# A change to a kernel

A Trainium2 kernel in Tile. Each change is traced through the code before it is run; then its result is given, and at the end why.

## The inputs

From the reference program:

~~~python
D_MODEL = 1024
BATCH = 1
SEQ = 256
DEPTH = 2
CTX_LEN = 256
GRID_W = 64
N_MIXERS = 4
Q_BLOCK = 128
ROPE_THETA = 10000.0
NORM_EPS = 1e-6
N_MOD = 9
D_FF = 2816
NEG_INF = -1e30
DA_QK_DIM = 64
DA_HEADS = D_MODEL // (2 * DA_QK_DIM)
DA_V_DIM = 2 * DA_QK_DIM
DA_QKV = 2 * DA_HEADS * 2 * DA_QK_DIM + DA_HEADS * DA_V_DIM
GA_HEAD_DIM = 128
GA_HEADS = D_MODEL // GA_HEAD_DIM
GA_KV_HEADS = 2
MLA_HEADS = 16
MLA_Q_RANK = 256
MLA_KV_RANK = 128
MLA_NOPE_DIM = 64
MLA_ROPE_DIM = 32
MLA_V_DIM = 64
SWA_HEAD_DIM = 64
SWA_HEADS = D_MODEL // SWA_HEAD_DIM
SWA_KV_HEADS = 2
WINDOW = 128
BAND = Q_BLOCK + 2 * WINDOW
DEPTH_2 = 1
HEAD_DIM = 64
DSA_GROUPS = ((128, 1), (512, 4), (2048, 16))
DSA_HEADS_PER_GROUP = 4
DSA_HEADS = DSA_HEADS_PER_GROUP * len(DSA_GROUPS)
MOBA_HEADS = 8
MOBA_BLOCK = 256
MOBA_TOPK = 3
MOBA_Q_CHUNK = 64
D_FF_2 = ((8 * D_MODEL // 3 + 127) // 128) * 128
DSA_WIDTH = DSA_HEADS * HEAD_DIM
MOBA_WIDTH = MOBA_HEADS * HEAD_DIM
EPS = 1e-6
NEG = -1e30
def setup_inputs(seed=0):
    out = dict(first_inputs(seed))
    for name, value in second_inputs(seed + 1).items():
        if name != "x":
            out[name + "_2"] = value
    return out
def setup_inputs(seed=0):
    import zlib
    import numpy as np
    out = dict(_drawn_inputs(seed))
    spreads = {}
    factors = {'da_subln': 4.321,
     'ga_q_norm': 8.0,
     'ga_k_norm': 8.0,
     'norm_ffn1_2': 8.0,
     'norm_mix_2': 8.0,
     'norm_ffn2_2': 23.447,
     'norm_final_2': 8.123}
    for name, (base, spread) in spreads.items():
        noise = np.random.default_rng([zlib.crc32(name.encode()), seed]).standard_normal(out[name].shape)
        drawn = base * np.exp(spread * noise) if base else spread * noise
        out[name] = __import__('jax').numpy.asarray(drawn.astype(out[name].dtype))
    for name, factor in factors.items():
        out[name] = (out[name] * factor).astype(out[name].dtype)
    return out
~~~

## The kernel

This version passes the check below. Parts that the changes do not touch are left out, as marked.

~~~python
from contextlib import ExitStack
import concourse.bass as bass
import concourse.tile as tile
from concourse import mybir
from concourse._compat import with_exitstack
F32 = mybir.dt.float32
F32R = mybir.dt.float32r
AF = mybir.ActivationFunctionType
ALU = mybir.AluOpType
AX = mybir.AxisListType
P = 128
D = 1024
KB = D // P
S = 256
DFF = 2816
# ... lines 16 to 35 stand in the diff
    pass
class Order:
    def __init__(self):
        self.todo = []
    def add(self, due, fn):
        self.todo.append((due, len(self.todo), fn))
# ... lines 42 to 44 left out
    def issue(self):
        for _, _, fn in sorted(self.todo, key=lambda x: x[:2]):
            fn()
class Kern:
    def __init__(self, ctx, tc, a):
        self.tc = tc
        self.nc = tc.nc
        self.a = a
        ep = lambda **kw: ctx.enter_context(tc.tile_pool(**kw))
        self.cp = ep(name="cp", bufs=1)
        self.rawp = ep(name="rawp", bufs=N_RAW)
        self.wsp = ep(name="wsp", bufs=N_WS)
        self.scrp = ep(name="scrp", bufs=N_SCR)
        self.sm = ep(name="sm", bufs=8)
        self.ar = ep(name="ar", bufs=N_ARENA)
        self.psp = ep(name="psp", bufs=8, space=bass.MemoryType.PSUM)
        self.dp = ep(name="dp", bufs=1, space=bass.MemoryType.DRAM)
        self.n = 0
        self.grow = {}
        self.rows_due = []
    def nm(self, s):
        self.n += 1
        return f"{s}{self.n}"
    def ps(self):
        return self.psp.tile([P, 512], F32, tag="ps", name=self.nm("ps"))
    def unit(self, shape, dt=F32):
        return self.ar.tile(shape, dt, tag="u", name=self.nm("u"))
    def scr(self, shape):
# ... lines 73 to 80 stand in the diff
    def split_scaled(self, hi, lo, src, scale):
        self.nc.scalar.activation(hi, src, AF.Copy, scale=scale)
        self.nc.vector.scalar_tensor_tensor(lo, src, scale, hi.bitcast(F32), ALU.mult, ALU.subtract)
    def mm3(self, out, lhi, llo, rhi, rlo, start, stop):
        mm = self.nc.tensor.matmul
        mm(out, lhi, rhi, start=start, stop=False)
        mm(out, lhi, rlo, start=False, stop=False)
        mm(out, llo, rhi, start=False, stop=stop)
    def wdma(self, src, shape):
        raw = self.rawp.tile(shape, F32, tag="raw", name=self.nm("raw"))
        self.nc.sync.dma_start(raw, src)
        return raw
    def wsplit(self, raw, arena=False):
        shape = raw.shape
        if arena:
            hi, lo = self.unit(shape, F32R), self.unit(shape, F32R)
        else:
            hi = self.wsp.tile(shape, F32R, tag="ws", name=self.nm("wh"))
            lo = self.wsp.tile(shape, F32R, tag="ws", name=self.nm("wl"))
        self.split(hi, lo, raw)
        return hi, lo
    def wload(self, src, shape, arena=False):
        return self.wsplit(self.wdma(src, shape), arena)
    def wdma256(self, w, c0):
        return [
            self.wdma(w[512 * x:512 * x + 512, c0:c0 + 256].rearrange("(k p) c -> p k c", p=P), [P, 4, 256])
            for x in range(2)
        ]
    def wcols(self, w, c0, nk=KB):
        return self.wload(w[:, c0:c0 + P].rearrange("(k p) c -> p k c", p=P), [P, nk, P])
    def wrows(self, w, k, arena=False):
        return self.wload(w[k * P:(k + 1) * P, :], [P, D], arena)
    def wpair(self, w, kp, c0, n=512, arena=False):
        return self.wload(
            w[kp * 256:(kp + 1) * 256, c0:c0 + n].rearrange("(k p) c -> p k c", p=P), [P, 2, n], arena
        )
    def setup(self):
        nc, a, cp = self.nc, self.a, self.cp
        self.ident = cp.tile([P, P], F32, name="ident")
        nc.sync.dma_start(self.ident, a["k_ident"])
        self.junk = cp.tile([P, 512], mybir.dt.bfloat16, name="junk")
        self.mhalf = cp.tile([P, 1], F32, name="mhalf")
# ... lines 123 to 126 left out
        pt = self.ps()
        nc.tensor.transpose(pt[:, 0:16], cc, self.ident[0:16, 0:16])
        self.sc = cp.tile([P, KB, 32], F32, name="sc")
        nc.vector.memset(self.sc, 0.0)
        nc.scalar.activation(
            self.sc[:, :, 0:2], pt[:, 0:16].rearrange("p (s k) -> p k s", s=2), AF.Silu
        )
        self.adab = [self.cols(a["ada_b"][0].rearrange("(k p) -> k p", p=P), 72, "adab0")]
        self.ng = self.cols(a["norm_g"].rearrange("l n (k p) -> (l n k) p", p=P), 96, "ng")
        self.mods = [cp.tile([P, 72, 2], F32, name=f"mods{i}") for i in range(2)]
# ... lines 137 to 142 stand in the diff
        nc, a, cp = self.nc, self.a, self.cp
        self.adab.append(self.cols(a["ada_b"][1].rearrange("(k p) -> k p", p=P), 72, "adab1"))
        n2 = self.scr([24, P])
        for i, nme in enumerate(("norm_ffn1_2", "norm_mix_2", "norm_ffn2_2")):
            nc.scalar.dma_start(n2[8 * i:8 * i + 8, :], a[nme].rearrange("b (k p) -> (b k) p", p=P))
        self.n2 = self.cols(None, 24, "n2c", rows=n2)
    def cols(self, src, n, name, rows=None):
        nc = self.nc
        if rows is None:
            rows = self.scr([n, P])
            nc.scalar.dma_start(rows, src)
        pt = self.ps()
        nc.tensor.transpose(pt[:, 0:n], rows, self.ident[0:n, 0:n])
# ... lines 156 to 168 stand in the diff
                    for h in range(ng // 2)]
            for g in range(ng):
                nc.tensor.matmul(
                    pm[32 * g:32 * g + 32, :], self.sc[:, k, :], raws[g // 2][:, g % 2 * 512:g % 2 * 512 + 512],
                    start=k == 0, stop=k == KB - 1,
                )
            yield
        np_ = 32 * ng
        ms = self.scr([P, 512])
        nc.scalar.activation(ms[0:np_, :], pm[0:np_, :], AF.Copy)
        yield
        pt = self.ps().rearrange("p (b c) -> p b c", c=P)
# ... lines 181 to 188 stand in the diff
                self.adab[i][:, c0:c0 + n].rearrange("p (g b) -> p g b", b=4), ALU.add)
        for j in range(3):
            if 3 * j + 1 in (2 * gi, 2 * gi + 1):
                self.mod_a(i, j)
            if 3 * j + 2 in (2 * gi, 2 * gi + 1):
                self.mod_g(i, j)
                self.rows_due.append((i, j))
    def fill(self, n=1):
        while n and self.pending:
            if next(self.pending[0], self) is self:
                self.pending.pop(0)
            else:
                n -= 1
    def mod_a(self, i, j):
        for s in range(2):
            m = 3 * j + 1
            self.nc.vector.scalar_tensor_tensor(
                self.amod[i][:, j, s, :], self.mods[i][:, m * 8:m * 8 + 8, s], 1.0,
                self.ng[:, (6 * i + 2 * j) * 8:(6 * i + 2 * j) * 8 + 8], ALU.add, ALU.mult,
            )
    def mod_g(self, i, j):
        for s in range(2):
            m = 3 * j + 2
            self.nc.vector.scalar_tensor_tensor(
                self.gmod[i][:, j, s, :], self.mods[i][:, m * 8:m * 8 + 8, s],
                1.0 if j == 1 else 0.5,
                self.ng[:, (6 * i + 2 * j + 1) * 8:(6 * i + 2 * j + 1) * 8 + 8], ALU.mult, ALU.mult,
            )
    def gate_rows(self):
        nc = self.nc
        for i, j in self.rows_due:
            pt = self.ps()
            nc.tensor.transpose(pt[0:16, 0:P], self.gmod[i][:, j, :, :].rearrange("p s k -> p (s k)"), self.ident)
            rows = self.scr([16, P])
            nc.vector.tensor_copy(rows, pt[0:16, 0:P])
            self.grow[i, j] = self.dp.tile([2, D], F32, name=f"grow{i}{j}")
            nc.sync.dma_start(self.grow[i, j].rearrange("s (k p) -> (s k) p", p=P), rows)
        self.rows_due = []
    def spread(self, row):
        g = self.unit([P, D])
        self.nc.sync.dma_start(g, row.to_broadcast([P, D]))
# ... lines 230 to 240 left out
    def rstd_of(self, ss, n, width):
        nc = self.nc
        v = self.small(width)
        nc.vector.tensor_scalar(v, ss, 1.0 / n, EPS, ALU.mult, ALU.add)
        r = self.small(width)
        nc.gpsimd.tensor_tensor(r, v, self.mhalf[:, 0:1].to_broadcast([P, width]), ALU.pow)
        return r
    def gated(self, h, y, g, half):
        nc = self.nc
        st = Rec()
        st.yg = []
        def products(k):
            if k == 0:
                st.ss = self.small(2)
            t = self.scr([P, 512])
            nc.vector.tensor_tensor(t, y[k], g[:, k * 512:(k + 1) * 512], ALU.mult)
            self.half_squares(y[k], st.ss[:, k:k + 1])
            st.yg.append(t)
        def stat():
            st.r = self.rstd(st.ss)
        def add():
            for k in range(2):
                sl = slice(k * 512, (k + 1) * 512)
                nc.vector.scalar_tensor_tensor(h[:, sl], st.yg[k], st.r, h[:, sl], ALU.mult, ALU.add)
        return [(-half, lambda: products(0)), (0.0, lambda: products(1)), (TUNE['gs'], stat), (TUNE['ga'], add)], TUNE['gt'], 0.6
    def plain(self, h, y, half, w=0.5):
        def add(k):
            sl = slice(k * 512, (k + 1) * 512)
            self.nc.vector.scalar_tensor_tensor(h[:, sl], y[k], w, h[:, sl], ALU.mult, ALU.add)
        return [(-half, lambda: add(0)), (0.0, lambda: add(1))], TUNE['pt'], half
    def begin(self, lT, nk, nt, w, tail):
        c = Rec()
        c.lT, c.nk, c.nt, c.w, c.tail = lT, nk, nt, w, tail
        c.y = [None] * nt
        c.ws = {}
        c.done = set()
        return c
# ... lines 278 to 280 left out
    def piece(self, c, t, ks, halves=(0, 1)):
        if c.y[t] is None:
            c.y[t] = [self.ps(), self.ps()]
        for hf in halves:
            sl = slice(hf * 512, (hf + 1) * 512)
            for k in ks:
                hi, lo = c.ws[k]
# ... lines 288 to 294 stand in the diff
                self.load_rows(c, (k0, k0 + 1))
# ... lines 296 to 301 stand in the diff
        step = 0.216 * 6 * tail
        for t in range(nt):
            for hf in range(2):
                for n in range(0, tail, TUNE['fine']):
                    o.add(step * (t + hf / 2 + n / tail / 2),
                          lambda t=t, hf=hf, n=n: self.piece(c, t, ks[n:n + TUNE['fine']], (hf,)))
        done = []
        for t in range(nt):
            steps, took, half = residual(t, c.y[t], step / 2)
            o.steps(step * (t + 1) + 0.2, steps)
            done.append((step * (t + 1) + 0.2 + took, half))
        nxt.enter(o, done, step * nt)
        o.issue()
    def to_features(self, out_hi, out_lo, src, nb, scale=1.0):
        pt = self.ps().rearrange("p (b t) -> p b t", t=P)
# ... lines 317 to 319 left out
    def transposed_probs(self, pT, p, t, nk):
        pt = self.ps().rearrange("p (b t) -> p b t", t=P)
# ... lines 322 to 325 left out
    def pipeline(self, items, stages, lags):
        for step in range(len(items) + max(x for x in lags if x is not None)):
            for fn, lag in zip(stages, lags):
                if lag is None:
                    fn(step)
                elif 0 <= step - lag < len(items):
                    fn(items[step - lag])
class Phase:
    T = S
    def __init__(self, k):
        self.k = k
        self.nc = k.nc
        self.a = k.a
        self.nt = self.T // P
# ... lines 340 to 343 left out
    def stats(self, t, half=0.0):
        k, h = self.k, self.h[t]
        st = Rec()
        def squares(hf):
            if hf == 0:
                st.ss = k.small(2)
            k.half_squares(h[:, hf * 512:(hf + 1) * 512], st.ss[:, hf:hf + 1])
        def rstd():
            st.r = k.rstd(st.ss)
        def rows():
            self.xn[t] = k.unit([P, D])
# ... lines 355 to 358 left out
    def turn(self, tiles, blocks):
# ... lines 360 to 367 left out
        c0 = tiles[0] * P
        for q, b in enumerate(blocks):
            hi, lo = self.xT.at(0, b, c0, c0 + w), self.xT.at(1, b, c0, c0 + w)
            if B is None:
                k.split_scaled(hi, lo, pt[:, q, :], A[:, b:b + 1])
            else:
                f = k.scr([P, w])
                nc.scalar.activation(f, pt[:, q, :], AF.Identity, scale=A[:, b:b + 1], bias=B[:, b:b + 1])
                nc.vector.tensor_copy(hi, f)
                nc.vector.tensor_tensor(lo, f, hi.bitcast(F32), ALU.subtract)
    def enter(self, o, done, t_end):
        self.xT = self.k.asplit(KB, self.T)
        self.xn = [None] * self.nt
        ready = []
        for t in range(self.nt):
# ... lines 383 to 385 left out
        self.go = max(t_end, ready[self.nt // 2 - 1] + (TUNE['t0'] + 3 * TUNE['tsp'] + 0.1 if self.T == 512 else TUNE['th'] + .1))
        self.ready = ready
        if self.T == 512:
            for s in range(2):
                for kk in range(4):
                    o.add(ready[2 * s + 1] + TUNE[('t0', 't1')[s]] + TUNE['tsp'] * kk,
                          lambda s=s, kk=kk: self.turn((2 * s, 2 * s + 1), (2 * kk, 2 * kk + 1)))
        else:
            for t in range(2):
                for kk in range(2):
                    o.add(ready[t] + TUNE['th'] * kk, lambda t=t, kk=kk: self.turn((t,), range(4 * kk, 4 * kk + 4)))
# ... lines 397 to 399 left out
    def columns(self, p, w, t0, t1):
        hi, lo = w
        for b in range(KB):
            self.k.mm3(p[:, t0:t1], hi[:, b, :], lo[:, b, :],
                       self.xT.at(0, b, t0, t1), self.xT.at(1, b, t0, t1), b == 0, b == KB - 1)
    def tokens(self, pp, w, kp, tiles, n=512):
        hi, lo = w
        for t in tiles:
            for q in range(2):
                b = 2 * kp + q
                self.k.mm3(pp[t][:, 0:n], self.xT.at(0, b, t * P, (t + 1) * P), self.xT.at(1, b, t * P, (t + 1) * P),
                           hi[:, q, :], lo[:, q, :], b == 0, b == KB - 1)
class Modulated(Phase):
    def __init__(self, k, i, j):
        self.i, self.j = i, j
        super().__init__(k)
    def scale(self, s):
        return self.k.amod[self.i][:, self.j, s, :]
    def bias(self, s):
        m = 3 * self.j
        return self.k.mods[self.i][:, m * 8:m * 8 + 8, s]
    def gates(self):
        self.k.gate_rows()
        self.g = [self.k.spread(self.k.grow[self.i, self.j][s:s + 1, :]) for s in range(self.nout // 2)]
# ... lines 424 to 429 stand in the diff
        self.w[q] = [k.wsplit(x) for x in k.wdma256(w, c0 + jp * 256)]
        self.p[q] = [k.ps(), k.ps()]
    def lead(self, o, t_end):
        if self.T == S:
            return self.lead_tokens(o, t_end)
        k = self.k
        self.begun = S
        self.w = [None, None]
        self.p = [[None, None] for _ in range(2)]
        def dma(q):
            if q == 0:
                self.raw = [None, None]
            w, c0 = (self.wg, self.wu)[q]
            self.raw[q] = k.wdma256(w, c0)
        def split(q):
            self.w[q] = [k.wsplit(x) for x in self.raw[q]]
            self.p[q] = [k.ps(), k.ps()]
        for q in range(2):
            o.add(t_end + TUNE['wd'] + q, lambda q=q: dma(q))
            o.add(t_end + TUNE['wx'] + 4 * q, lambda q=q: split(q))
            for c in range(2):
                o.add(self.go + 5.2 * q + 2.6 * c, lambda q=q, c=c: self.half(q, c, 0, S))
    def lead_tokens(self, o, t_end):
        k = self.k
        self.w, self.p = [None, None], [[None, None] for _ in range(2)]
        self.tw, raw, self.tok = {}, {}, {}
        parts = [(0, 0), (0, 1), (1, 0)]
        def dma(jp, q):
            w, c0 = (self.wg, self.wu)[q]
            raw[jp, q] = k.wdma256(w, c0 + jp * 256)
        def split(jp, q):
            self.tw[jp, q] = [k.wsplit(x, arena=jp > 0) for x in raw[jp, q]]
        for n, (jp, q) in enumerate(parts):
            o.add(t_end + TUNE['ld'] + TUNE['lsp'] * n, lambda jp=jp, q=q: dma(jp, q))
            o.add(t_end + TUNE['ld'] + 1 + TUNE['lsp'] * n, lambda jp=jp, q=q: split(jp, q))
            for t in range(2):
                at = (self.go, self.ready[1] + TUNE['th'] + .1)[t]
                o.add(at + 2.6 * n, lambda jp=jp, q=q, t=t: self.token_half(jp, q, t))
    def token_half(self, jp, q, t):
        if q == 0:
            self.tok[jp, t] = self.k.ps()
        p = self.tok[jp, t][:, 256 * q:256 * q + 256]
        for b in range(KB):
            hi, lo = self.tw[jp, q][b // 4]
            self.k.mm3(p, self.xT.at(0, b, t * P, (t + 1) * P), self.xT.at(1, b, t * P, (t + 1) * P),
                       hi[:, b % 4, :], lo[:, b % 4, :], b == 0, b == KB - 1)
    def token_post(self, jp, t):
        k, nc = self.k, self.nc
        p = self.tok[jp, t]
        sg, hf = k.scr([P, 256]), k.scr([P, 256])
        nc.scalar.activation(sg, p[:, 0:256], AF.Silu)
        nc.vector.tensor_tensor(hf, sg, p[:, 256:512], ALU.mult)
        def turn():
            u, b0, sl = 2 * jp // 4, 2 * jp % 4, slice(t * P, (t + 1) * P)
            k.to_features(self.hT.hi[u][:, b0:b0 + 2, sl], self.hT.lo[u][:, b0:b0 + 2, sl], hf, 2)
        return turn
    def half(self, q, c, t0, t1):
        p = self.p[q][c]
        for b in range(KB):
            hi, lo = self.w[q][b // 4]
            cc = slice(c * P, (c + 1) * P)
            self.k.mm3(p[:, t0:t1], hi[:, b % 4, cc], lo[:, b % 4, cc],
                       self.xT.at(0, b, t0, t1), self.xT.at(1, b, t0, t1), b == 0, b == KB - 1)
    def post(self, j, pg, pu):
        k, T = self.k, self.T
        sg = k.scr([P, T])
        self.nc.scalar.activation(sg, pg[:, 0:T], AF.Silu)
        hf = k.scr([P, T])
        self.nc.vector.tensor_tensor(hf, sg, pu[:, 0:T], ALU.mult)
        k.split(self.hT.at(0, j), self.hT.at(1, j), hf)
# ... lines 500 to 506 stand in the diff
            first = 2
            self.begun = 0
            (w, c0) = self.wu
            self.tw[1, 1] = [k.wsplit(x) for x in k.wdma256(w, c0 + 256)]
            self.next_pair(0, first)
# ... lines 512 to 518 left out
            for t in range(2):
                late.append(self.token_post(1, t))
        for jp in range(first, NJ // 2):
            t0 = self.begun if jp == 0 else 0
            for q in range(2):
                p = self.p[q]
# ... lines 525 to 532 stand in the diff
                        self.post(2 * jp + c, pg[c], p[c])
# ... lines 534 to 543 stand in the diff
        self.T = T
        super().__init__(k, i, j)
        self.nout = self.nt
        w = self.a["ffn_w_in"][i, j // 2]
        self.wg, self.wu, self.wd = (w, 0), (w, DFF), self.a["ffn_w_out"][i, j // 2]
class FirstFfn(ModFfn):
    fills = 1
    def start(self):
        nc, k, a = self.nc, self.k, self.a
        self.begun = self.T
        self.xT = k.asplit(KB, self.T)
        self.xn = [None] * 4
        self.p = [[k.ps() for _ in range(2)] for _ in range(2)]
        self.w = [[None, None], [None, None]]
        self.h = [k.unit([P, D]) for _ in range(4)]
# ... lines 559 to 562 left out
        def dma_mod(b):
            mod.append([
                k.wdma(a["ada_w"][0, :, q * D + b * P:q * D + (b + 1) * P].rearrange("(k p) c -> p k c", p=P),
                       [P, KB, P]) for q in range(2)])
        def dma_w(x):
            w[x] = [k.wdma(src[512 * x:512 * x + 512, c0:c0 + 256].rearrange("(k p) c -> p k c", p=P), [P, 4, 256])
                    for src, c0 in (self.wg, self.wu)]
# ... lines 570 to 572 left out
        def mod_products(b):
            pm = k.ps()
            for kk in range(KB):
                for q in range(2):
                    g = 32 * (2 * (kk % 2) + q)
                    nc.tensor.matmul(pm[g:g + 32, 0:P], k.sc[:, kk, :], mod[b][q][:, kk, :],
                                     start=kk < 2, stop=kk >= KB - 2)
            ms = k.scr([P, P])
            nc.scalar.activation(ms, pm[:, 0:P], AF.Copy)
            return pm, ms
        def mod_columns(b, pm, ms):
            pc = pm[:, 256:260].rearrange("p (q s) -> p q s", q=2)
            nc.tensor.matmul(pc, ms, k.sel, start=True, stop=True)
            mv = k.mods[0].rearrange("p (m k) s -> p m k s", k=KB)[:, 0:2, b, :]
            bv = k.adab[0].rearrange("p (m k) -> p m k", k=KB)[:, 0:2, b:b + 1]
            nc.vector.tensor_tensor(mv, pc, bv.to_broadcast([P, 2, 2]), ALU.add)
            nc.vector.scalar_tensor_tensor(k.amod[0][:, 0, :, b], k.mods[0][:, KB + b, :], 1.0,
                                           k.ng[:, b:b + 1].to_broadcast([P, 2]), ALU.add, ALU.mult)
        def turn_in(b):
            pt = k.ps()
# ... lines 593 to 595 left out
        def modulate(b, pt):
# ... lines 597 to 601 left out
            hi, lo = self.xT.at(0, b), self.xT.at(1, b)
            nc.vector.tensor_copy(hi, f)
            nc.vector.tensor_tensor(lo, f, hi.bitcast(F32), ALU.subtract)
        def products(b, q):
            for c in range(2):
                hi, lo = self.w[q][b // 4]
# ... lines 608 to 620 left out
        for b in range(KB + 1):
            if b < KB:
                pm, ms = mod_products(b)
                nt = turn_in(b)
# ... lines 625 to 639 left out
class PlainFfn(Ffn, Phase):
    fills = 0
    def __init__(self, k, n, wg, wu, wd):
        super().__init__(k)
        self.n = n
        self.wg, self.wu, self.wd = (wg, 0), (wu, 0), wd
# ... lines 646 to 648 left out
    def residual(self, t, y, half):
        return self.k.plain(self.h[t], y, half)
class DiffAttention(Modulated):
    T = 512
# ... lines 653 to 689 left out
    def rope_in(self, r):
# ... lines 691 to 694 left out
        sc = 0.125 if r.part == 0 else 1.0
        k.split_scaled(r.dst[:, 0, S:512], r.dst[:, 1, S:512], r.p[:, S:512], sc)
    def rope_out(self, r):
# ... lines 698 to 703 left out
        sc = 0.125 if r.part == 0 else 1.0
        k.split_scaled(r.dst[:, 0, 0:S], r.dst[:, 1, 0:S], f, sc)
    def body(self, nxt):
# ... lines 707 to 752 left out
        def scores(it):
# ... lines 754 to 760 left out
            nm, den, r = k.small(2), k.small(2), k.small(2)
            for sb in range(2):
                pr = slice(64 * sb, 64 * sb + 64)
                sc = k.ps()
                tq, tk = slice(t * P, (t + 1) * P), slice(g.k0 * P, 512)
                k.mm3(sc[:, 0:w], q[pr, 0, tq], q[pr, 1, tq], kk[pr, 0, tk], kk[pr, 1, tk], True, True)
                nc.vector.tensor_reduce(nm[:, sb:sb + 1], sc[:, 0:w], AX.X, ALU.max, negate=True)
                nc.scalar.activation(e[:, sb, 0:w], sc[:, 0:w], AF.Exp,
                                     bias=nm[:, sb:sb + 1], accum_out=den[:, sb:sb + 1])
# ... lines 770 to 772 left out
            nc.vector.scalar_tensor_tensor(x, den[:, 0:1], self.nlam, r[:, 1:2], ALU.mult, ALU.mult)
            it.pm = k.scr([P, 512])
            nc.vector.scalar_tensor_tensor(it.pm[:, 0:w], e[:, 1, 0:w], x, e[:, 0, 0:w], ALU.mult, ALU.add)
        def turn(it):
            g = it.g
            if it.tt == 0:
                g.pT = [k.unit([P, 4, S], F32R) for _ in range(2)]
            k.transposed_probs(g.pT, it.pm, it.tt, g.nk)
        def values(it):
# ... lines 782 to 784 left out
            g.po = k.ps()
# ... lines 786 to 792 left out
        def square_sums(it):
# ... lines 794 to 800 left out
            nc.vector.tensor_tensor(v1, g.po[:, S:S + 2], g.r0, ALU.mult)
            nc.vector.tensor_tensor(v1, v1, g.r0, ALU.mult)
            rs = k.rstd_of(v1, P, 2)
            g.rs = k.small(2)
            nc.vector.tensor_tensor(g.rs, rs, g.r0, ALU.mult)
        def outs(it):
# ... lines 807 to 813 left out
                                    g.rs[:, tt:tt + 1].to_broadcast([P, P]), k.ident)
            nc.vector.tensor_tensor(of, of, g.po[:, S:2 * S], ALU.mult)
            c = slice(g.s * S, (g.s + 1) * S)
            k.split(self.oT.at(0, g.h)[:, c], self.oT.at(1, g.h)[:, c], of)
        def between(step):
            if late:
# ... lines 820 to 826 stand in the diff
        ahead = [[] for _ in range(48)]
        for n, kk in enumerate(TUNE["dw"]):
            ahead[kk].append(lambda n=n: k.load_rows(c, (n,)))
        ahead[TUNE["dg"]].append(self.gates)
# ... lines 831 to 837 stand in the diff
        nxt.h = h
        k.contract(c, self.residual, nxt)
class GroupedAttention(Modulated):
    T = 512
    nout = 2
    def lead(self, o, t_end):
        k = self.k
        self.w = self.a["ga_w_in"][0]
        self.pq = [[None] * 2 for _ in range(2)]
        self.rope_tables(o, t_end)
        def piece(kp):
            if kp == 0:
                self.pq[0] = [k.ps() for _ in range(2)]
# ... lines 851 to 857 left out
    def rope_tables(self, o, t_end):
        nc, k, a = self.nc, self.k, self.a
        def load():
            self.rt = k.unit([P, 2, 2, P])
            nc.sync.dma_start(self.rt, a["k_rope128"])
            self.gn = k.unit([P, 2, P])
            nc.sync.dma_start(self.gn[:, 0, :], a["ga_q_norm"].to_broadcast([P, P]))
            nc.sync.dma_start(self.gn[:, 1, :], a["ga_k_norm"].to_broadcast([P, P]))
        def fold():
            rt, gn = self.rt, self.gn
            self.tabs = tabs = k.unit([P, 2, 2, 2, P])
            sw = lambda x: x.rearrange("p (e two) -> p e two", two=2)
            for qk in range(2):
                for t in range(2):
                    nc.vector.tensor_tensor(tabs[:, qk, t, 0, :], rt[:, t, 0, :], gn[:, qk, :], ALU.mult)
                    for par in range(2):
                        nc.vector.tensor_tensor(
                            sw(tabs[:, qk, t, 1, :])[:, :, par], sw(rt[:, t, 1, :])[:, :, par],
                            sw(gn[:, qk, :])[:, :, 1 - par], ALU.mult)
        self.fold = fold
        o.add(t_end - 8, load)
    def rope(self, dst, src, tabs, nh):
        nc, k = self.nc, self.k
        cs, sn = tabs
        t1, t2 = k.scr([P, nh * P]), k.scr([P, nh * P])
        v = lambda x: x.rearrange("p (h d) -> p h d", d=P)
        nc.vector.tensor_tensor(v(t1), v(src), cs[:, None, :].to_broadcast([P, nh, P]), ALU.mult)
        sw = lambda x: x.rearrange("p (h e two) -> p h e two", two=2, e=P // 2)
        s4 = sn.rearrange("p (e two) -> p e two", two=2)
        for par in range(2):
            nc.vector.tensor_tensor(
                sw(t2)[:, :, :, par], sw(src)[:, :, :, 1 - par],
                s4[:, None, :, par].to_broadcast([P, nh, P // 2]), ALU.mult,
            )
        nc.vector.tensor_tensor(dst, t1, t2, ALU.add)
    def heads(self, p, t, qk, nh):
# ... lines 894 to 904 left out
        else:
            nc.vector.tensor_tensor(tok.rearrange("p (h d) -> p h d", d=P), xn.rearrange("p (h d) -> p h d", d=P),
                                    self.gn[:, 1:2, :].to_broadcast([P, nh, P]), ALU.mult)
        return tok
    def body(self, nxt):
        nc, k, a = self.nc, self.k, self.a
        qT = k.asplit(8, S)
        kT = k.asplit(2, 512)
        v = [k.unit([P, 4, S], F32R) for _ in range(2)]
        def q_heads(c, t):
            tok = self.heads(self.pq[c][t], t, 0, 4)
            sl = slice(t * P, (t + 1) * P)
            return lambda: k.to_features(qT.hi[c][:, :, sl], qT.lo[c][:, :, sl], tok, 4, GA_SCALE)
        def k_heads(pp, t):
            tok = self.heads(pp[t], t, 1, 2)
            sl = slice(t * P, (t + 1) * P)
            return lambda: k.to_features(kT.hi[0][:, :, sl], kT.lo[0][:, :, sl], tok, 2)
# ... lines 922 to 926 left out
        for t in range(4):
            pk.append(k.ps())
# ... lines 929 to 936 left out
        self.pq[1] = [None, None]
        wq = [k.wpair(self.w, kp, 512) for kp in range(4)]
        self.pq[1][0] = k.ps()
        for kp in range(4):
            self.tokens(self.pq[1], wq[kp], kp, (0,))
            if kp in (1, 3) and todo:
# ... lines 943 to 949 stand in the diff
            if kp == 0:
                self.pq[1][1] = k.ps()
                turns[0] = q_heads(1, 0)
            self.tokens(self.pq[1], wq[kp], kp, (1,))
            if kp == 3:
                turns[1] = q_heads(1, 1)
        for kp in range(4):
            more[TUNE["gp"][kp]].append(lambda kp=kp: late_piece(kp))
        more[TUNE["q0"]].append(lambda: turns[0]())
        more[TUNE["q1"]].append(lambda: turns[1]())
        oT = k.asplit(8, S)
        c = k.begin(oT, 8, 2, a["ga_w_out"][0], 6)
        for step, fn in zip(TUNE["gw"], (lambda: k.load_rows(c, (0, 1)), self.gates,
                                         lambda: k.piece(c, 0, (0, 1)), lambda: k.piece(c, 1, (0, 1)))):
            more[step].append(fn)
# ... lines 965 to 972 left out
        def scores(it):
            g, t = it.g, it.t
            sc = k.ps()
            k.mm3(sc, qT.at(0, g.x, t * P, (t + 1) * P), qT.at(1, g.x, t * P, (t + 1) * P),
                  kT.at(0, g.kv), kT.at(1, g.kv), True, True)
            nm, den, r = k.small(1), k.small(1), k.small(1)
            nc.vector.tensor_reduce(nm, sc, AX.X, ALU.max, negate=True)
            it.e = k.unit([P, 512])
            nc.scalar.activation(it.e, sc, AF.Exp, bias=nm, accum_out=den)
            nc.vector.reciprocal(r, den)
            if t == 0:
                nc.scalar.activation(it.e, it.e, AF.Copy, scale=r)
            else:
                nc.vector.tensor_scalar(it.e, it.e, r, None, ALU.mult)
# ... lines 987 to 994 stand in the diff
                g.pT = [k.unit([P, 4, S], F32R) for _ in range(2)]
            k.transposed_probs(g.pT, it.e, it.t, 4)
        def values(it):
            g = it.g
            if it.t == 0:
                return
            po = k.ps()
            for b in range(4):
                k.mm3(po[:, 0:S], v[0][:, b, g.kv * P:(g.kv + 1) * P], v[1][:, b, g.kv * P:(g.kv + 1) * P],
# ... lines 1004 to 1010 stand in the diff
    def scale(self, s):
        return self.k.n2[:, 8:16]
    def residual(self, t, y, half):
        return self.k.plain(self.h[t], y, half, 0.5)
    def project(self, c0):
        p = self.k.ps()
        self.columns(p, self.k.wcols(self.w, c0), 0, S)
        return p[:, 0:S]
    def lead(self, o, t_end):
# ... lines 1020 to 1023 left out
        def load_pats():
            self.pats = [k.unit([P, 2, 2, S]) for _ in range(2)]
# ... lines 1026 to 1029 left out
        def values(t, kp):
            if kp == 0:
                self.pv[t] = k.ps()
            self.tokens(self.pv, wv[kp], kp, (t,))
        for kp in range(4):
            o.add(t_end + TUNE['hd'] + 2.6 * kp, lambda kp=kp: load(kp))
            for t in range(2):
                at = (self.go, self.ready[1] + TUNE['th'] + .1)[t]
                o.add(at + 1.3 * kp, lambda t=t, kp=kp: values(t, kp))
        o.add(t_end, load_pats)
    def attend(self, jobs, each):
        nc, k = self.nc, self.k
        items = []
        for oT, ob, heads in jobs:
            j = Rec()
            j.dst = (oT.at(0, ob), oT.at(1, ob))
            for hi, grp in enumerate(heads):
                hd = Rec()
                hd.j, hd.grp, hd.first, hd.last = j, grp, hi == 0, hi == len(heads) - 1
# ... lines 1049 to 1052 left out
        def scores(it):
            grp, t = it.hd.grp, it.t
            wd = (t + 1) * P
            it.e = e = k.unit([P, len(grp), S])
            for g, (qT, kT, pb, base, pat, slope, v) in enumerate(grp):
                pr = slice(base, base + 64)
                sc = k.ps()
                k.mm3(sc[:, 0:wd], qT.at(0, pb, t * P, (t + 1) * P)[pr, :], qT.at(1, pb, t * P, (t + 1) * P)[pr, :],
                      kT.at(0, pb, 0, wd)[pr, :], kT.at(1, pb, 0, wd)[pr, :], True, True)
                nc.vector.scalar_tensor_tensor(e[:, g, 0:wd], self.pats[pat // 2][:, pat % 2, t, 0:wd], slope,
                                               sc[:, 0:wd], ALU.mult, ALU.add)
            nm, den, r = k.small(1), k.small(1), k.small(1)
# ... lines 1065 to 1080 left out
        def values(it):
# ... lines 1082 to 1087 left out
            ng = len(hd.grp)
# ... lines 1089 to 1096 left out
    def body(self, nxt):
# ... lines 1098 to 1146 left out
        def up(wsrc, nk, y, x):
            hi, lo = k.wcols(wsrc, x * P, nk)
# ... lines 1149 to 1154 left out
        def gated_b(x):
            th = k.scr([P, S])
# ... lines 1157 to 1181 left out
        def merge(x):
            p = k.ps()
            hi, lo = wa[x // 4]
            cc = slice(x % 4 * P, (x % 4 + 1) * P)
            for b in range(2):
                k.mm3(p[:, 0:S], hi[:, b, cc], lo[:, b, cc], ya.at(0, b), ya.at(1, b), b == 0, b == 1)
            f = k.scr([P, S])
            nc.vector.scalar_tensor_tensor(f, ta[x // 4][:, x % 4, :], 1.0, p[:, 0:S], ALU.add, ALU.mult)
# ... lines 1190 to 1195 left out
        for t in range(2):
            h[t] = k.unit([P, D])
            nc.sync.dma_start(h[t], hd[t])
        nxt.h = h
        k.contract(c, self.residual, nxt)
class Final(Phase):
    def enter(self, o, done, t_end):
        nc, k, a = self.nc, self.k, self.a
        def load():
            self.g = k.unit([P, D])
            nc.sync.dma_start(self.g, a["norm_final_2"].rearrange("(b d) -> b d", b=1).to_broadcast([P, D]))
        o.add(t_end - 8, load)
        for t in range(2):
            st = Rec()
            def squares(hf, t=t, st=st):
                if hf == 0:
                    st.ss = k.small(2)
                k.half_squares(self.h[t][:, hf * 512:(hf + 1) * 512], st.ss[:, hf:hf + 1])
            def store(t=t, st=st):
                r = k.rstd(st.ss)
                x = k.unit([P, D])
                for hf in range(2):
                    sl = slice(hf * 512, (hf + 1) * 512)
                    nc.vector.scalar_tensor_tensor(x[:, sl], self.h[t][:, sl], r, self.g[:, sl], ALU.mult, ALU.mult)
# ... lines 1220 to 1222 left out
    def body(self, nxt):
        pass
def run(k):
    nc, a = k.nc, k.a
    k.setup()
    f0 = FirstFfn(k, 0, 0, 512)
    phases = [
        f0, DiffAttention(k, 0, 1), ModFfn(k, 0, 2, 512),
        ModFfn(k, 1, 0, 512), GroupedAttention(k, 1, 1), ModFfn(k, 1, 2, S),
        PlainFfn(k, 0, a["ffn1_gate_2"][0], a["ffn1_up_2"][0], a["ffn1_down_2"][0]),
        HybridMixer(k),
        PlainFfn(k, 2, a["ffn2_gate_2"][0], a["ffn2_up_2"][0], a["ffn2_down_2"][0]),
        Final(k),
# ... lines 1236 to 1249 stand in the diff
    run(Kern(ctx, tc, a))
def constants():
    import numpy as np
    f4 = np.float32
    def rope(rot, by_features=False):
        rows = S // 64
# ... lines 1256 to 1263 left out
        if by_features:
            swap = np.zeros((P, S), f4)
            swap[np.arange(P), np.arange(P) ^ 1] = 1.0
            return np.ascontiguousarray(
                np.stack([np.tile(cs.T, (2, 1)), np.tile(sn.T, (2, 1)), swap], axis=1))
# ... lines 1269 to 1310 left out
~~~

## The check

Each version is built for the chip and then run in the instruction-level simulator with its race detector on. The run must end, and the outputs must be finite and agree with the reference within bounds. A version can fail by a data race, a semaphore race, a deadlock, NaN or inf, wrong values, a read of memory that it has not written, or a refusal by the build. The simulator fills memory that was never written with NaN and refuses most reads of bytes that still belong to an earlier tile. Tile gives a tile its slot at its first write; tiles of one tag take their slots in the order in which the code first writes them, while other ready work may be reordered; a deadlock over slots is found when the kernel is built.

## Change 1, to the kernel above

~~~diff
--- before.py
+++ after.py
@@ -16,20 +16,27 @@
 NJ = DFF // P
 EPS = 1e-6
 GA_SCALE = 128.0 ** -0.5
-TUNE = dict(nda=4, fe=0, gs=1.6, ga=2.6, gt=3.9, sr=1.0, sw=1.8, st=2.8, t0=1.2, t1=0.0, tsp=0.6, go5=3.1, th=0.9, go2=1.9,
+TUNE = dict(cf=2, nda=4, fe=0, gs=1.6, ga=2.6, gt=3.9, sr=1.0, sw=1.8, st=2.8, t0=1.2, t1=0.0, tsp=0.6, go5=3.1, th=0.9, go2=1.9,
             pt=0.8, wd=-10, wx=-5, ld=-15, lsp=2.6, fine=2, gf=2, gp=[0, 1, 2, 3], q0=4, q1=7, gl=3, gv=6, gw=[12, 14, 19, 20], dl=[1, 2, 3, 4], dw=[23, 24, 25, 26], dp=[28, 30, 32, 33, 34, 35], dg=32, ds=1.13, hl=[1, 2], hx=20, hd=-13)
 N_RAW = 5
 N_WS = 8
 N_SCR = 6
 N_ARENA = 34
 class Split:
-    def __init__(self, pool, tag, name, nblk, width):
+    def __init__(self, pool, tag, name, nblk, width, lazy=False):
         self.width = width
         self.kpu = 1024 // width
         n = -(-nblk // self.kpu)
-        self.hi = [pool.tile([P, self.kpu, width], F32R, tag=tag, name=f"{name}_h{i}") for i in range(n)]
-        self.lo = [pool.tile([P, self.kpu, width], F32R, tag=tag, name=f"{name}_l{i}") for i in range(n)]
+        self.hi, self.lo = [None] * n, [None] * n
+        self.new = lambda c: pool.tile([P, self.kpu, width], F32R, tag=tag, name=f"{name}_{c}")
+        if not lazy:
+            for u in range(n):
+                self.make(u)
+    def make(self, u):
+        self.hi[u], self.lo[u] = self.new(f"h{u}"), self.new(f"l{u}")
     def at(self, which, k, c0=0, c1=None):
+        if self.hi[k // self.kpu] is None:
+            self.make(k // self.kpu)
         u = (self.hi if which == 0 else self.lo)[k // self.kpu]
         return u[:, k % self.kpu, c0:(self.width if c1 is None else c1)]
 class Rec:
@@ -73,8 +80,8 @@
         return self.scrp.tile(shape, F32, tag="scr", name=self.nm("scr"))
     def small(self, n):
         return self.sm.tile([P, n], F32, tag=f"sm{n}", name=self.nm("sm"))
-    def asplit(self, nblk, width):
-        return Split(self.ar, "u", self.nm("s"), nblk, width)
+    def asplit(self, nblk, width, lazy=False):
+        return Split(self.ar, "u", self.nm("s"), nblk, width, lazy)
     def split(self, hi, lo, src):
         self.nc.scalar.activation(hi, src, AF.Copy)
         self.nc.vector.tensor_tensor(lo, src, hi.bitcast(F32), ALU.subtract)
@@ -137,6 +144,10 @@
         self.amod = [cp.tile([P, 3, 2, KB], F32, name=f"amod{i}") for i in range(2)]
         self.gmod = [cp.tile([P, 3, 2, KB], F32, name=f"gmod{i}") for i in range(2)]
         self.sel = cp.tile([P, 2, 2], F32, name="sel")
+        self.ones = cp.tile([P, 2, 32], F32, name="ones")
+        nc.vector.memset(self.ones, 0.0)
+        for s in range(2):
+            nc.vector.memset(self.ones[:, s, s:s + 1], 1.0)
         iv = self.ident.rearrange("p (h q r) -> p h q r", h=2, q=2)
         nc.vector.tensor_tensor(self.sel, iv[:, 0, :, 0:2], iv[:, 1, :, 0:2], ALU.add)
     def setup_late(self):
@@ -156,13 +167,35 @@
         t = self.cp.tile([P, n], F32, name=name)
         nc.vector.tensor_copy(t, pt[:, 0:n])
         return t
-    def ada_group(self, i, gi):
+    def ada_group(self, i, gi, vector=False):
         nc = self.nc
         w = self.a["ada_w"][i]
         ng = 4 if gi < 4 else 2
-        pm = self.ps()
-        for k in range(KB):
-            c0 = gi * 2048
+        c0 = gi * 2048
+        if vector:
+            acc = [[self.unit([P, D]) for _ in range(ng // 2)] for _ in range(2)]
+            for k in range(KB):
+                if k == 2:
+                    self.gate_rows()
+                for h in range(ng // 2):
+                    raw = self.wdma(w[k * P:(k + 1) * P, c0 + h * 1024:c0 + h * 1024 + 1024], [P, D])
+                    for s in range(2):
+                        x = self.sc[:, k, s:s + 1]
+                        if k == 0:
+                            nc.vector.tensor_scalar(acc[s][h], raw, x, None, ALU.mult)
+                        else:
+                            nc.vector.scalar_tensor_tensor(acc[s][h], raw, x, acc[s][h], ALU.mult, ALU.add)
+                    yield
+            pm = self.ps()
+            for s in range(2):
+                for g in range(ng):
+                    nc.tensor.matmul(
+                        pm[32 * g:32 * g + 32, :], self.ones[:, s, :], acc[s][g // 2][:, g % 2 * 512:g % 2 * 512 + 512],
+                        start=s == 0, stop=s == 1,
+                    )
+        else:
+            pm = self.ps()
+        for k in range(0 if vector else KB):
             if k == 2:
                 self.gate_rows()
             raws = [self.wdma(w[k * P:(k + 1) * P, c0 + h * 1024:c0 + h * 1024 + 1024], [P, D])
@@ -181,8 +214,8 @@
         for b in range(4):
             nc.tensor.transpose(pt[:, b, 0:np_], ms[0:np_, b * P:(b + 1) * P], self.ident[0:np_, 0:np_])
         pt = pt[:, :, 0:np_].rearrange("p b (g r) -> p g b r", r=32)
+        n = 4 * ng
         c0 = 16 * gi
-        n = 4 * ng
         for s in range(2):
             nc.vector.tensor_tensor(
                 self.mods[i][:, c0:c0 + n, s].rearrange("p (g b) -> p g b", b=4), pt[:, :, :, s],
@@ -288,7 +321,7 @@
                 self.mm3(c.y[t][hf], c.lT.at(0, k, t * P, (t + 1) * P), c.lT.at(1, k, t * P, (t + 1) * P),
                          hi[:, sl], lo[:, sl], k == 0, k == c.nk - 1)
                 c.done.add((t, k))
-    def contract(self, c, residual, nxt):
+    def contract(self, c, residual, nxt, fills=0):
         nk, nt, tail = c.nk, c.nt, c.tail
         for k0 in range(0, nk - tail, 2):
             if k0 not in c.ws:
@@ -296,6 +329,9 @@
             for t in range(nt):
                 if (t, k0) not in c.done:
                     self.piece(c, t, (k0, k0 + 1))
+            self.fill(fills)
+        if fills:
+            self.fill(99)
         ks = range(nk - tail, nk)
         self.load_rows(c, ks, arena=True)
         o = Order()
@@ -424,6 +460,7 @@
     def residual(self, t, y, half):
         return self.k.gated(self.h[t], y, self.g[t // 2], half)
 class Ffn:
+    ada = ((), ())
     def next_pair(self, q, jp):
         k = self.k
         w, c0 = (self.wg, self.wu)[q]
@@ -500,7 +537,8 @@
     def body(self, nxt):
         k, T = self.k, self.T
         k.table(AF.Silu)
-        self.hT = k.asplit(NJ, T)
+        k.pending = self.ada[0]
+        self.hT = k.asplit(NJ, T, lazy=T == 512)
         first = 0
         late = []
         if T == S:
@@ -525,8 +563,8 @@
                 for c in range(2):
                     if t0 < T:
                         self.half(q, c, t0, T)
-                    if jp:
-                        k.fill(self.fills)
+                    if 0 < jp < 9:
+                        k.fill(1)
                     if late:
                         late.pop(0)()
                     if q:
@@ -534,10 +572,14 @@
                 pg = p
                 if jp + 1 < NJ // 2:
                     self.next_pair(q, jp + 1)
+            if jp == 8:
+                k.fill(99)
         nxt.h = self.h
         if self.gates:
             self.gates()
-        k.contract(k.begin(self.hT, NJ, self.nt, self.wd, 4 if self.nt == 4 else 6), self.residual, nxt)
+        k.pending = self.ada[1]
+        k.contract(k.begin(self.hT, NJ, self.nt, self.wd, 4 if self.nt == 4 else 6), self.residual, nxt,
+                   TUNE["cf"] if self.ada[1] else 0)
 class ModFfn(Ffn, Modulated):
     fills = 0
     def __init__(self, k, i, j, T):
@@ -820,7 +862,6 @@
                 late.pop(0)()
             if todo and (24 - len(todo)) * TUNE['ds'] <= step:
                 todo.pop(0)()
-            k.fill(1)
             for fn in ahead[step]:
                 fn()
         c = k.begin(self.oT, 8, 4, a["da_w_out"][0], 4)
@@ -831,7 +872,6 @@
         for n, kk in enumerate(TUNE["dp"]):
             ahead[kk].append(lambda n=n: k.piece(c, 3 - n // 2, (2 * (n % 2), 2 * (n % 2) + 1)))
         k.pipeline(items, (scores, between, turn, values, square_sums, outs), (0, None, *TUNE['dl']))
-        k.fill(99)
         for t in range(4):
             h[t] = k.unit([P, D])
             nc.sync.dma_start(h[t], hd[t])
@@ -943,7 +983,6 @@
                 todo.pop(0)()
         while todo:
             todo.pop(0)()
-        k.pending = [k.ada_group(1, 4)]
         more = [[] for _ in range(32)]
         turns = {}
         def late_piece(kp):
@@ -987,8 +1026,6 @@
         def between(step):
             for fn in more[step]:
                 fn()
-            if step >= TUNE["gf"]:
-                k.fill(1)
         def turn(it):
             g = it.g
             if it.t == 0:
@@ -1004,7 +1041,6 @@
                       g.pT[0][:, b, :], g.pT[1][:, b, :], b == 0, b == 3)
             k.split(oT.at(0, g.x), oT.at(1, g.x), po[:, 0:S])
         k.pipeline(items, (scores, between, turn, values), (0, None, TUNE['gl'], TUNE['gv']))
-        k.fill(99)
         self.h = nxt.h = self.h[0:2]
         k.contract(c, self.residual, nxt)
 class HybridMixer(Phase):
@@ -1236,14 +1272,11 @@
     ]
     f0.start()
     k.setup_late()
-    k.pending = [k.ada_group(0, gi) for gi in range(1, 5)]
+    dve = lambda *groups: [k.ada_group(i, gi, True) for i, gi in groups]
+    f0.ada = dve((0, 1), (0, 2)), dve((0, 3))
+    phases[2].ada = dve((0, 4), (1, 0)), dve((1, 1))
+    phases[3].ada = dve((1, 2), (1, 4)), dve((1, 3))
     for n, ph in enumerate(phases):
-        if isinstance(ph, DiffAttention):
-            k.fill(99)
-            k.pending = [k.ada_group(1, gi) for gi in range(TUNE['nda'])]
-        if n == 2:
-            k.pending = [k.ada_group(1, gi) for gi in range(TUNE['nda'], 4)]
-            ph.fills = 1
         ph.body(phases[n + 1] if n + 1 < len(phases) else None)
 @with_exitstack
 def tile_hybrid_stack(ctx: ExitStack, tc: tile.TileContext, a: dict):
~~~

### Trace

1. The diff, hunk by hunk.
- TUNE gains `cf=2`. `Split` gains `lazy`, creating each hi/lo pair at its first `at`; these are tag "u" tiles.
- `asplit` passes `lazy` through.
- `setup` adds `ones`, [P,2,32] F32 in `cp`, with three memsets.
- `ada_group` gains a `vector` form: 2 × ng/2 accumulators of tag "u", "raw" tiles, vector products, then one "ps" tile `pm` written by matmuls with `ones`.
- The order of `n` and `c0` swaps.
- `contract` gains `fills`: `self.fill(fills)` after each k0 and `self.fill(99)` before the tail.
- `Ffn` gains `ada`; `body` sets `k.pending`, makes `hT` lazy for T=512, fills at 0<jp<9, finishes at jp 8, and passes `cf` to `contract`.
- The attention phases lose their fills.
- `run` spreads the groups over phases 0, 2 and 3.

2. `Split` lazy. Width 512 gives kpu = 2; NJ = 22 gives n = 11, so 22 units. `post` reaches `hT` through `at(0, j)` and `at(1, j)`. The first call makes both tiles and the second finds them. Could `self.hT.hi[u]` in `token_post` meet None? That path is for T == S, where `lazy=T == 512` is False. Closed.

3. `ones`. It is zeroed, then column s of block s is set to 1. `ones[:, s, :]` is a [128,32] stationary operand, so rows 32g+s of `pm` receive the column sum of acc[s], and the other rows receive zero. All 32 rows of each quadrant are written with `start=s == 0`, then accumulated at s = 1. Does a start for g = 1 clear the written bits of g = 0? The Trainium skill's PSUM page says the clearing covers the bank × the quadrants written, and the quadrants differ. The later transposes read [0:np_], which is fully written. The layout matches the old `self.sc[:, k, :]` products, so values agree up to fp32 rounding.

4. Vector products. At k = 0, `tensor_scalar(acc, raw, x, None, ALU.mult)` writes the whole [P,1024] unit; later k reads and writes it in place at identical addresses. `x` is a [P,1] slice of `sc`, set in `setup`. Both tensor inputs start at partition 0. Raw tiles are consumed at once, so five raw slots turn over. The operands are legal.

5. Space. Pools: raw 5×4096 = 20480, ws 8×4096 = 32768, scr 6×2048 = 12288, arena 34×4096 = 139264; sum 204800. Visible `cp`: ident 512, junk 1024, mhalf 4, sc 1024, adab 576, ng 384, mods 1152, amod 384, gmod 384, sel 16, n2c 96, ones 256; sum 5812. Together that is 210612, against about 208 KiB. The small pool and left-out tiles also belong here, so the total cannot be completed. The growth is only 256 bytes, and nothing printed shows an overflow.

6. Who produces the modulation before use? f0.ada[0] does groups (0,1),(0,2), giving m = 2..5; `gates` of f0 needs m = 2 and phase 1 needs m = 3,4,5. f0.ada[1] does (0,3), m = 6,7, which phase 2's entry needs. Phase 2 does (0,4), m = 8, before its gates, then (1,0), and (1,1) in its contract. Phase 3 does (1,2),(1,4), then (1,3) before phase 4. Each is issued before its consumer.

7. Fills in the body. `yield` sits inside the h loop, so a four-wide group has 16 product yields plus one after `ms`: 17. Body jp 1..8 gives 8·4 = 32 fills, and `fill(99)` at jp 8 finishes both. Arena at jp 8: h 4, xT 8, hT 9·2 = 18, acc 4; sum 34. This fits exactly, and the accumulators are freed before the hT pair of jp 9.

8. Arena in f0's contract. h 4, hT 22, spread rows 2, acc 4 make 32; xT is no longer needed. The tail's 8 arena units come after k < 18 has been consumed and `fill(99)` has been issued. This closes.

9. PSUM in f0's contract. `body` calls `contract(..., TUNE["cf"] ...)` with cf = 2, nk = 22, nt = 4, tail = 4. At k0 = 0, for t = 0..3, `piece` runs `c.y[t] = [self.ps(), self.ps()]` and writes both halves with start. That is 4·2 = 8 tiles of [P,512] F32, 2 KiB each: every slot of `psp` (`bufs=8`) and every bank. They stay live until the residual reads them, after the tail has been accumulated.

10. Does the group need a "ps" tile in that span? `gates()` has emptied `rows_due` just before, so `gate_rows()` at k = 2 allocates nothing. The fills go: k0 = 0 gives yields 1,2; k0 = 8 gives 9,10; k0 = 14 gives 15,16; k0 = 16 resumes after the sixteenth and reaches `pm = self.ps()`, the matmuls and the `ms` copy. `pm` is a ninth tile of tag "ps", requested while all eight y tiles are live. The following `pt = self.ps()` would need another slot, though `pm` can be released after `ms`.

11. Could reordering save it, by running the tail and residual of t = 0 ahead of `pm`? Tail matmuls write existing y tiles, and their weights need raw and arena slots that can be had. Freeing y[0] requires `products(k)`: `t = self.scr([P, 512])` is written by `tensor_tensor(t, y[k], ...)`. In the group, `ms = self.scr([P, 512])` is written by `activation(ms[0:np_, :], pm[0:np_, :], AF.Copy)`, earlier in the code. Tiles of one tag are first written in code order, so `t` of the residual cannot be written before `ms`. `ms` needs `pm`, `pm` needs a y slot, and that y slot needs `t`. The cycle closes on every schedule.

12. Was this span free of such a request before? Formerly no fill stood inside `contract`; groups ran in bodies or between phases, and DiffAttention drained with `fill(99)` before most of its y tiles were first written. Phases 2 and 3 repeat the fault, since both have T = 512 and a non-empty ada[1].

13. Removed fills in the attention phases take only their own instructions with them. Pending lists are empty there, because the contract just before each of these phases issues `fill(99)`.

14. Weighing. Values, coverage of the modulation groups, arena counts and operand legality close; the hidden part of the space sum stays open with small growth. The certain fault is the ninth PSUM tile in f0's contract, locked in a cycle with the eight y tiles through the order of the "scr" tag. The forecast is a slot deadlock found while the kernel is built.

Verdict before the run: it deadlocks (chance of passing: 4 in 100).

### Result

The version deadlocked.

~~~text
DeadlockException: Deadlock detected!
Tile ps436_2803 (needed by I-2804, InstMatmult from kernel.py::192) is waiting for a slot of tag 'ps' of pool 'psp' (bufs=8); all of that tag's slots are held by ps360_2199, ps361_2200, ps362_2213, ps363_2214, ps364_2227, ps365_2228, ps366_2241, ps367_2242.
Tile wh555_3426 (needed by I-3428, InstActivation from kernel.py::86) is waiting for a slot of tag 'ws' of pool 'wsp' (bufs=8); all of that tag's slots are held by wh467_2951, wh474_2979, wh484_3012, wh503_3092, wl468_2952, wl475_2980, wl485_3013, wl504_3093.
Tile raw577_3614 (needed by I-3615, InstDMACopy from kernel.py::98) is waiting for a slot of tag 'raw' of pool 'rawp' (bufs=5); all of that tag's slots are held by raw554_3424, raw558_3461, raw562_3498, raw566_3535, raw574_3584.
If the tiles on a line above must be live at the same time, raise bufs= for their tag or give some of them another tag.
  line 1340, in kernel: with _tile.TileContext(nc) as tc:
~~~

## Trying a fix

Steps 9 to 11 found it: ps436_2803, wanted by I-2804 at line 192, is `pm`, and the eight holders ps360_2199 to ps367_2242 are the y tiles. The PSUM half of the group must run after tile 0's residual; `contract` serves all three phases.

~~~diff
--- before.py
+++ after.py
@@ -330,7 +330,6 @@
                 if (t, k0) not in c.done:
                     self.piece(c, t, (k0, k0 + 1))
-            self.fill(fills)
-        if fills:
-            self.fill(99)
+            if k0 + 2 < nk - tail:
+                self.fill(fills)
         ks = range(nk - tail, nk)
         self.load_rows(c, ks, arena=True)
@@ -347,4 +346,6 @@
             o.steps(step * (t + 1) + 0.2, steps)
             done.append((step * (t + 1) + 0.2 + took, half))
+        if fills:
+            o.add(done[0][0], lambda: self.fill(99))
         nxt.enter(o, done, step * nt)
         o.issue()
~~~

Eight fills of two stop after the sixteenth product; `pm`, `ms` and `pt` are issued at about 9.28, after tile 0's residual has read both its y tiles. At most six y tiles are then live. The four accumulators now live beside the eight tail units: 4 + 4 + 2 + 4 + 8 = 22 of 34. No group in `contract` feeds the phase entered there. Left-out lead lines and the space total remain the risk. Chance of passing: 83 in 100.

The patched version passed the check.

The run confirms slots and values together, not either hunk alone; the patched version was not run on a chip. The place of the drain after tile 0's reads rests on `Order.steps`, whose lines are left out; it is read as adding each step's offset to the given start. The patch cures the fault for the check: products are still issued inside the long loop, while the PSUM half moves into the tail. Two statements are wrong. "must run after tile 0's residual": finishing before the first y tile would serve too. "No group in `contract` feeds the phase entered there": (1,1) gives m = 2 to phase 3's gates, which read it later.

## Why change 1 failed

The rule stated under "The check" decides: a slot is given at first write, and tiles of one tag are first written in code order, so the residual's `t` is first written after the group's `ms`, and no later residual can release a slot ahead of the group. The message lists no 'scr' wait; that link rests on the code. Before the change `contract` held no fills, so in phases 0, 2 and 3 no group asked for PSUM between the first y pieces and the residual.

On a chip. The build stops while the instructions are being ordered, so no program exists and nothing reaches a chip.

The trace in hindsight. Steps 9 to 11 decided it. Step 12 is false where it says DiffAttention drained "before most of its y tiles were first written": `TUNE["dp"]` puts pieces for t = 3, 2 and 1 in the pipeline, six of eight tiles ahead of `fill(99)`, if the left-out item list reaches step 35. That phase was safe because t = 0's two tiles came after the drain. Step 12's claim that phases 2 and 3 repeat the fault was not run by itself. Step 5's open space sum is settled: the patched version keeps `ones` and was built.

To carry over. When background work is interleaved into a loop that holds accumulators, count the tiles of each shared tag that are live at every trip where the generator asks for one. Where they hold all the slots, check whether their release needs a tile, of that tag or another, that code order puts behind one of the generator's.
